# Hybrid forgetting-softmax and stick-breaking attention layer with adaptive and DeepNorm normalization

A Trainium2 kernel in Tile, and a series of changes to it. Each change is traced through the code, then its result is given.

The kernel normalizes eight 128-row blocks of x, transposes and modulates them into `u_hi` and `u_lo`, and projects them to queries, keys, values and gates with matmuls on high and low parts. Eight head pairs follow: pairs 0 to 3 run stick-breaking attention and pairs 4 to 7 run softmax attention with forget-gate sums from `fb`. The unit loop emits `att_scores`, then `att_transpose` two units later, then `att_pv` once both row blocks of a group are transposed. Between them `fill` advances generators for the remaining projections, most of them for the next pair, and for the forget sums and the output gate, and a last loop applies `w_out`, the gate, the residual and the final norm. Tiles share slots by tag, and the framework derives the semaphores from which tile each instruction reads or writes.

## The reference

~~~python
import jax, jax.numpy as jnp
from jax import lax
import numpy as np
D_MODEL = 1024
BATCH = 1
SEQ = 1024
DEPTH = 1
CHUNK = 64
Q_BLOCK = 128
HEAD_DIM = 64
FOX_HEADS = 8
SB_HEADS = 8
FOX_WIDTH = FOX_HEADS * HEAD_DIM
SB_WIDTH = SB_HEADS * HEAD_DIM
MIX_WIDTH = FOX_WIDTH + SB_WIDTH
IN_SPLITS = (FOX_WIDTH, FOX_WIDTH, FOX_WIDTH, FOX_WIDTH, FOX_HEADS,
             SB_WIDTH, SB_WIDTH, SB_WIDTH, SB_WIDTH)
IN_WIDTH = 4 * FOX_WIDTH + FOX_HEADS + 4 * SB_WIDTH
DEEPNORM_ALPHA = (2.0 * DEPTH) ** 0.25
DEEPNORM_BETA = (8.0 * DEPTH) ** -0.25
LN_EPS = 1e-5
kernel_name = "hybrid_fox_stickbreaking_deepnorm_adaln"
def _layer_norm(x, gain=None, bias=None):
    xf = x.astype(jnp.float32)
    mu = jnp.mean(xf, axis=-1, keepdims=True)
    var = jnp.mean(jnp.square(xf - mu), axis=-1, keepdims=True)
    y = (xf - mu) * lax.rsqrt(var + LN_EPS)
    if gain is not None:
        y = y * gain.astype(jnp.float32) + bias.astype(jnp.float32)
    return y
def _split_columns(h):
    outs, off = [], 0
    for w in IN_SPLITS:
        outs.append(h[..., off:off + w])
        off += w
    return outs
def _to_heads(t, n_heads):
    b, s, _ = t.shape
    return t.reshape(b, s, n_heads, HEAD_DIM).transpose(0, 2, 1, 3)
def _from_heads(t):
    b, h, s, d = t.shape
    return t.transpose(0, 2, 1, 3).reshape(b, s, h * d)
def _fox_block(q, k, v, f_q, f_k, q_pos, k_pos):
    scale = HEAD_DIM ** -0.5
    s = jnp.einsum('bhqd,bhkd->bhqk', q, k).astype(jnp.float32) * scale
    s = s + (f_q[..., :, None] - f_k[..., None, :])
    causal = k_pos[None, :] <= q_pos[:, None]
    s = jnp.where(causal, s, -jnp.inf)
    p = jax.nn.softmax(s, axis=-1)
    return jnp.einsum('bhqk,bhkd->bhqd', p.astype(v.dtype), v)
def _stick_breaking_block(q, k, v, q_pos, k_pos):
    scale = HEAD_DIM ** -0.5
    z = jnp.einsum('bhqd,bhkd->bhqk', q, k).astype(jnp.float32) * scale
    strict = k_pos[None, :] < q_pos[:, None]
    log_beta = jax.nn.log_sigmoid(z)
    log_keep = jnp.where(strict, jax.nn.log_sigmoid(-z), 0.0)
    later = lax.cumsum(log_keep, axis=3, reverse=True) - log_keep
    w = jnp.where(strict, jnp.exp(log_beta + later), 0.0)
    return jnp.einsum('bhqk,bhkd->bhqd', w.astype(v.dtype), v)
def setup_inputs(seed: int = 0) -> dict:
    key = jax.random.key(seed)
    ks = jax.random.split(key, 16)
    x = jax.random.normal(ks[0], (BATCH, SEQ, D_MODEL), jnp.float32)
    c = jax.random.normal(ks[1], (BATCH, D_MODEL), jnp.float32)
    w_ada = jax.random.normal(ks[2], (DEPTH, D_MODEL, 3 * D_MODEL), jnp.float32) * (0.5 * D_MODEL ** -0.5)
    b_ada = 0.02 * jax.random.normal(ks[3], (DEPTH, 3 * D_MODEL), jnp.float32)
    col_scale = []
    for idx, w in enumerate(IN_SPLITS):
        is_value = idx in (2, 6)
        col_scale.append(jnp.full((w,), DEEPNORM_BETA if is_value else 1.0, jnp.float32))
    col_scale = jnp.concatenate(col_scale)
    w_in = jax.random.normal(ks[4], (DEPTH, D_MODEL, IN_WIDTH), jnp.float32) * (D_MODEL ** -0.5) * col_scale
    b_f = 2.0 + 0.5 * jax.random.normal(ks[5], (DEPTH, FOX_HEADS), jnp.float32)
    w_out = jax.random.normal(ks[6], (DEPTH, MIX_WIDTH, D_MODEL), jnp.float32) * (MIX_WIDTH ** -0.5) * DEEPNORM_BETA
    ln_g = 1.0 + 0.02 * jax.random.normal(ks[7], (DEPTH, D_MODEL), jnp.float32)
    ln_b = 0.02 * jax.random.normal(ks[8], (DEPTH, D_MODEL), jnp.float32)
    return {"x": x, "c": c, "w_ada": w_ada, "b_ada": b_ada, "w_in": w_in, "b_f": b_f,
            "w_out": w_out, "ln_g": ln_g, "ln_b": ln_b}
def reference(x, c, w_ada, b_ada, w_in, b_f, w_out, ln_g, ln_b):
    dtype = x.dtype
    seq = x.shape[1]
    n_blocks = seq // Q_BLOCK
    pos = jnp.arange(seq, dtype=jnp.int32)
    for layer in range(DEPTH):
        mod = jax.nn.silu(c) @ w_ada[layer] + b_ada[layer]
        shift = mod[:, :D_MODEL]
        scale = mod[:, D_MODEL:2 * D_MODEL]
        gate = mod[:, 2 * D_MODEL:]
        u = (_layer_norm(x) * (1.0 + scale[:, None, :].astype(jnp.float32))
             + shift[:, None, :].astype(jnp.float32)).astype(dtype)
        h = u @ w_in[layer]
        fq, fk, fv, fg, ff, sq, sk, sv, sg = _split_columns(h)
        log_f = jax.nn.log_sigmoid(ff.astype(jnp.float32) + b_f[layer].astype(jnp.float32))
        f_cum = jnp.cumsum(log_f, axis=1).transpose(0, 2, 1)
        fq, fk, fv = _to_heads(fq, FOX_HEADS), _to_heads(fk, FOX_HEADS), _to_heads(fv, FOX_HEADS)
        sq, sk, sv = _to_heads(sq, SB_HEADS), _to_heads(sk, SB_HEADS), _to_heads(sv, SB_HEADS)
        fox_out, sb_out = [], []
        for i in range(n_blocks):
            qs, ke = i * Q_BLOCK, (i + 1) * Q_BLOCK
            q_pos, k_pos = pos[qs:ke], pos[:ke]
            fox_out.append(_fox_block(fq[:, :, qs:ke], fk[:, :, :ke], fv[:, :, :ke],
                                      f_cum[:, :, qs:ke], f_cum[:, :, :ke], q_pos, k_pos))
            sb_out.append(_stick_breaking_block(sq[:, :, qs:ke], sk[:, :, :ke], sv[:, :, :ke],
                                                q_pos, k_pos))
        y_fox = _from_heads(jnp.concatenate(fox_out, axis=2)) * jax.nn.silu(fg)
        y_sb = _from_heads(jnp.concatenate(sb_out, axis=2)) * jax.nn.silu(sg)
        y = jnp.concatenate([y_fox, y_sb], axis=-1) @ w_out[layer]
        resid = DEEPNORM_ALPHA * x.astype(jnp.float32) + gate[:, None, :].astype(jnp.float32) * y.astype(jnp.float32)
        x = _layer_norm(resid, ln_g[layer], ln_b[layer]).astype(dtype)
    return x
_drawn_inputs = setup_inputs
def setup_inputs(seed=0):
    import zlib
    import numpy as np
    out = dict(_drawn_inputs(seed))
    spreads = {}
    factors = {'b_ada': 8.0, 'b_f': 64.0, 'ln_g': 8.19, 'ln_b': 8.56}
    for name, (base, spread) in spreads.items():
        noise = np.random.default_rng([zlib.crc32(name.encode()), seed]).standard_normal(out[name].shape)
        drawn = base * np.exp(spread * noise) if base else spread * noise
        out[name] = __import__('jax').numpy.asarray(drawn.astype(out[name].dtype))
    for name, factor in factors.items():
        out[name] = (out[name] * factor).astype(out[name].dtype)
    return out
~~~

## The kernel

This version passes the check below.

~~~python
from contextlib import ExitStack
import concourse.bass as bass
import concourse.tile as tile
from concourse import mybir
from concourse.masks import make_identity
from concourse._compat import with_exitstack
F32 = mybir.dt.float32
F32R = mybir.dt.float32r
AF = mybir.ActivationFunctionType
ALU = mybir.AluOpType
P = 128
SEQ = 1024
D = 1024
NB = 8
NPAIR = 8
HD = 64
EPS = 1e-5
ALPHA = 2.0 ** 0.25
SCALE = HD ** -0.5
MASKED = -1.0e30
BIG = 3.0e38
@with_exitstack
def tile_hybrid_layer(
    ctx: ExitStack,
    tc: tile.TileContext,
    x: bass.AP,
    c_t: bass.AP,
    b_ss: bass.AP,
    b_gate: bass.AP,
    w_ss: bass.AP,
    w_gate: bass.AP,
    w_qkg: bass.AP,
    w_vf: bass.AP,
    w_v: bass.AP,
    b_f: bass.AP,
    w_out: bass.AP,
    ln_g: bass.AP,
    ln_b: bass.AP,
    out: bass.AP,
):
    nc = tc.nc
    cp = ctx.enter_context(tc.tile_pool(name="const", bufs=1))
    sb = ctx.enter_context(tc.tile_pool(name="sb", bufs=1))
    ps = ctx.enter_context(tc.tile_pool(name="ps", bufs=1, space=bass.MemoryType.PSUM))
    dr = ctx.enter_context(tc.tile_pool(name="dr", bufs=1, space=bass.MemoryType.DRAM))
    def big(tag, bufs, name, dt=F32, shape=None):
        return sb.tile(shape or [P, 1024], dt, tag=tag, bufs=bufs, name=name)
    def att_tile(name, dt=F32):
        return big("att", 5, name, dt)
    def pt_tile(which, name, dt=F32R, shape=None):
        return big("pth" if which == 0 else "ptl", 3, name, dt, shape)
    def acc_tile(name):
        return ps.tile([P, 512], F32, tag="acc", bufs=2, name=name)
    def t_tile(name):
        return ps.tile([P, 512], F32, tag="T", bufs=2, name=name)
    def s_tile(name):
        return ps.tile([P, 2, 512], F32, tag="S", bufs=2, name=name)
    ident = cp.tile([P, P], F32, tag="ident", name="ident")
    make_identity(nc, ident)
    tri = cp.tile([P, P], F32, tag="tri", name="tri")
    nc.gpsimd.memset(tri, 1.0)
    nc.gpsimd.affine_select(out=tri, in_=tri, pattern=[[1, P]], base=0,
                            channel_multiplier=-1, compare_op=ALU.is_ge, fill=0.0)
    ones = cp.tile([P, P], F32, tag="ones", name="ones")
    nc.gpsimd.memset(ones, 1.0)
    mhalf = cp.tile([P, 1], F32, tag="mhalf", name="mhalf")
    nc.gpsimd.memset(mhalf, -0.5)
    y_dr = dr.tile([NPAIR, P, SEQ], F32, tag="y_dr", name="y_dr")
    f_dr = dr.tile([8, SEQ], F32, tag="f_dr", name="f_dr")
    def load_w(key, src, n):
        r = sb.tile([P, 528], F32, tag="wraw", bufs=2, name=f"wr_{key}")
        nc.sync.dma_start(r[:, :n], src)
        return r
    def split_w(key, r, n):
        hi = sb.tile([P, 528], F32R, tag="whi", bufs=5, name=f"wh_{key}")
        lo = sb.tile([P, 528], F32R, tag="wlo", bufs=5, name=f"wl_{key}")
        nc.gpsimd.tensor_scalar(hi[:, :n], r[:, :n], 1.0, 1.0, op0=ALU.mult, op1=ALU.mult)
        nc.gpsimd.tensor_tensor(lo[:, :n], r[:, :n], hi.bitcast(F32)[:, :n], op=ALU.subtract)
        return hi, lo
    def fetch_half(p, m, h):
        r = load_w(f"{p}_{m}_{h}", w_qkg[p, m, h], 512)
        return split_w(f"{p}_{m}_{h}", r, 512)
    def fetch_m(p, m):
        return [fetch_half(p, m, h) for h in range(2)]
    wss_sb = []
    def load_ss(kb):
        t = sb.tile([P, NB, 256], F32, tag="v", bufs=3, name=f"wss_{kb}")
        nc.sync.dma_start(t, w_ss[kb])
        wss_sb.append(t)
    c_sb = cp.tile([P, NB], F32, tag="c_sb", name="c_sb")
    nc.sync.dma_start(c_sb, c_t)
    load_ss(0)
    xt = []
    def load_x(t):
        xi = att_tile(f"x_{t}") if t < 5 else pt_tile(0, f"x_{t}", F32)
        nc.sync.dma_start(xi, x[t * P:(t + 1) * P, :])
        xt.append(xi)
    for t in range(4):
        load_x(t)
    bss_sb = cp.tile([P, NB, 2], F32, tag="bss", name="bss_sb")
    nc.sync.dma_start(bss_sb, b_ss)
    load_ss(1)
    for t in range(4, NB):
        load_x(t)
    cm = cp.tile([P, NB], F32, tag="cm", name="cm")
    sc = cp.tile([P, NB], F32, tag="sc", name="sc")
    nc.scalar.activation(cm, c_sb, AF.Tanh, scale=0.5)
    nc.vector.scalar_tensor_tensor(sc, cm, 1.0, c_sb, op0=ALU.add, op1=ALU.mult)
    nc.vector.tensor_scalar(sc, sc, 0.5, None, op0=ALU.mult)
    def ln_stats(src, name):
        st = sb.tile([P, 2, 6], F32, tag="st", bufs=3, name=f"st_{name}")
        nc.vector.bn_stats(st[:, 0, :], src[:, 0:512])
        nc.vector.bn_stats(st[:, 1, :], src[:, 512:1024])
        mv = sb.tile([P, 2], F32, tag="mv", bufs=3, name=f"mv_{name}")
        nc.vector.bn_aggr(mv, st)
        rs = sb.tile([P, 2], F32, tag="rs", bufs=3, name=f"rs_{name}")
        nc.vector.tensor_scalar_add(rs[:, 0:1], mv[:, 1:2], EPS)
        nc.gpsimd.tensor_tensor(rs[:, 0:1], rs[:, 0:1], mhalf, op=ALU.pow)
        return mv, rs
    u_hi = [big(f"u{kb}", 1, f"uh_{kb}", F32R) for kb in range(NB)]
    u_lo = [big(f"v{kb}", 1, f"ul_{kb}", F32R) for kb in range(NB)]
    modc = cp.tile([P, NB, 2], F32, tag="modc", name="modc")
    def norm_x(t):
        mv, rs = ln_stats(xt[t], f"a{t}")
        nc.vector.tensor_scalar(rs[:, 1:2], mv[:, 0:1], rs[:, 0:1], -1.0, op0=ALU.mult, op1=ALU.mult)
        nc.scalar.activation(xt[t], xt[t], AF.Identity, scale=rs[:, 0:1], bias=rs[:, 1:2])
    def mod_columns(kb):
        w = wss_sb[kb]
        mp = t_tile(f"mp_{kb}")
        if kb < 2:
            for s in range(2):
                for kt in range(NB):
                    nc.tensor.matmul(mp[:, s:s + 1], w[:, kt, s * P:(s + 1) * P], sc[:, kt:kt + 1],
                                     start=(kt == 0), stop=(kt == NB - 1))
        else:
            parts = [sb.tile([P, 256], F32, tag=g, bufs=2, name=f"macc_{g}_{kb}") for g in ("tm", "yt")]
            for kt in range(NB):
                acc = parts[kt % 2]
                if kt < 2:
                    nc.vector.tensor_scalar(acc, w[:, kt, :], sc[:, kt:kt + 1], None, op0=ALU.mult)
                else:
                    nc.vector.scalar_tensor_tensor(acc, w[:, kt, :], sc[:, kt:kt + 1], acc,
                                                   op0=ALU.mult, op1=ALU.add)
            for s in range(2):
                for i, acc in enumerate(parts):
                    nc.tensor.matmul(mp[:, s:s + 1], acc[:, s * P:(s + 1) * P], ones[:, 0:1],
                                     start=(i == 0), stop=(i == 1))
        nc.vector.tensor_tensor(modc[:, kb, :], mp[:, 0:2], bss_sb[:, kb, :], op=ALU.add)
        nc.vector.tensor_scalar_add(modc[:, kb, 0:1], modc[:, kb, 0:1], 1.0)
    u32 = {}
    def u_half(kb, h):
        if h == 0:
            u32[kb] = big("k", 3, f"u32_{kb}")
        s = slice(h * 512, h * 512 + 512)
        tp = t_tile(f"xT_{kb}_{h}")
        for j in range(4):
            nc.tensor.transpose(tp[:, j * P:(j + 1) * P], xt[4 * h + j][:, kb * P:(kb + 1) * P], ident)
        nc.scalar.activation(u32[kb][:, s], tp, AF.Identity,
                             scale=modc[:, kb, 0:1], bias=modc[:, kb, 1:2])
        nc.scalar.copy(u_hi[kb][:, s], u32[kb][:, s])
        eng = nc.vector if h == 0 else nc.gpsimd
        eng.tensor_tensor(u_lo[kb][:, s], u32[kb][:, s], u_hi[kb].bitcast(F32)[:, s], op=ALU.subtract)
    def evac_q(p, ch, acc, qst):
        s = slice(ch * 512, ch * 512 + 512)
        for h in range(2):
            r = slice(h * HD, h * HD + HD)
            o = slice((1 - h) * HD, (1 - h) * HD + HD)
            nc.scalar.activation(qst[h][r, s], acc[r, :], AF.Copy, scale=SCALE)
            nc.vector.scalar_tensor_tensor(qst[h][o, s], acc[r, :], SCALE, qst[h].bitcast(F32)[r, s],
                                           op0=ALU.mult, op1=ALU.subtract)
    def evac_k(p, ch, acc, kst, klo):
        s = slice(ch * 512, ch * 512 + 512)
        for h in range(2):
            r = slice(h * HD, h * HD + HD)
            o = slice((1 - h) * HD, (1 - h) * HD + HD)
            nc.scalar.copy(kst[h][r, s], acc[r, :])
            kf = kst[h].bitcast(F32)
            nc.sync.dma_start(kf[o, s], kf[r, s])
            nc.vector.tensor_tensor(klo[r, s], acc[r, :], kf[r, s], op=ALU.subtract)
    def evac_g(p, ch, acc, sg):
        s = slice(ch * 512, ch * 512 + 512)
        nc.scalar.activation(sg[:, s], acc, AF.Tanh, scale=0.5)
        nc.vector.scalar_tensor_tensor(sg[:, s], sg[:, s], 1.0, acc, op0=ALU.add, op1=ALU.mult)
    def m_step(acc, tiles, kt, ch):
        hi, lo = tiles[kt // 4]
        c = slice((kt % 4) * P, (kt % 4) * P + P)
        s = slice(ch * 512, ch * 512 + 512)
        nc.tensor.matmul(acc, hi[:, c], u_hi[kt][:, s], start=(kt == 0), stop=False)
        nc.tensor.matmul(acc, hi[:, c], u_lo[kt][:, s], start=False, stop=False)
        nc.tensor.matmul(acc, lo[:, c], u_hi[kt][:, s], start=False, stop=(kt == NB - 1))
    qst, kst, klo, sgt, vt = {}, {}, {}, {}, {}
    def make_q(p):
        qst[p] = [big("q", 3, f"q_{p}_{h}", F32R) for h in range(2)]
    def make_k(p):
        kst[p] = [big("k", 3, f"k_{p}_{h}", F32R) for h in range(2)]
        klo[p] = big("kl", 2, f"kl_{p}", F32R)
    def make_g(p):
        sgt[p] = big("sg", 2, f"sg_{p}")
    def evac_m(p, m, ch, acc):
        if m == 0:
            evac_q(p, ch, acc, qst[p])
        elif m == 1:
            evac_k(p, ch, acc, kst[p], klo[p])
        else:
            evac_g(p, ch, acc, sgt[p])
    def gen_m(p, m):
        tiles = fetch_m(p, m)
        yield
        (make_q, make_k, make_g)[m](p)
        for ch in ((1, 0) if m == 2 and p >= 4 else (0, 1)):
            acc = acc_tile(f"m_{p}_{m}_{ch}")
            for kt in range(NB):
                m_step(acc, tiles, kt, ch)
                if kt == NB - 1:
                    evac_m(p, m, ch, acc)
                if kt % 2 == 1:
                    yield
    fsb = cp.tile([P, NB, 8], F32, tag="fsb", name="fsb")
    def gen_v(g):
        n = 264 if g == 2 else 256
        quarters = []
        for h in range(4):
            src = w_vf[h] if g == 2 else w_v[g - (g > 2), h]
            quarters.append(split_w(f"v{g}_{h}", load_w(f"v{g}_{h}", src, 2 * n), 2 * n))
        yield
        for p in (2 * g, 2 * g + 1):
            vt[p] = sb.tile([P, NB, 256], F32R, tag="v", bufs=3, name=f"v_{p}")
        for t in range(NB):
            acc = acc_tile(f"v_{g}_{t}")
            ts_ = slice(t * P, (t + 1) * P)
            for kt in range(NB):
                hi, lo = quarters[kt // 2]
                s = slice((kt % 2) * n, (kt % 2) * n + n)
                nc.tensor.matmul(acc[:, :n], u_hi[kt][:, ts_], hi[:, s], start=(kt == 0), stop=False)
                nc.tensor.matmul(acc[:, :n], u_lo[kt][:, ts_], hi[:, s], start=False, stop=False)
                nc.tensor.matmul(acc[:, :n], u_hi[kt][:, ts_], lo[:, s], start=False, stop=(kt == NB - 1))
                if kt == 3:
                    yield
            for i in range(2):
                v4 = vt[2 * g + i].rearrange("p t (x c) -> p t x c", c=HD)
                a4 = acc[:, i * P:(i + 1) * P].rearrange("p (x c) -> p x c", c=HD)
                nc.scalar.copy(v4[:, t, 0::3, :], a4)
                nc.vector.tensor_tensor(v4[:, t, 1:3, :], a4, v4.bitcast(F32)[:, t, 0::3, :],
                                        op=ALU.subtract)
            if g == 2:
                nc.vector.tensor_tensor(fsb[:, t, :], acc[:, 256:264], bf_sb, op=ALU.add)
            yield
    def forget_logs():
        ff = fsb.rearrange("p t h -> p (t h)")
        ab = cp.tile([P, 64], F32, tag="fab", name="fab")
        lf = cp.tile([P, NB, 8], F32, tag="flf", name="flf")
        l2 = lf.rearrange("p t h -> p (t h)")
        pre = cp.tile([P, NB, 8], F32, tag="fpre", name="fpre")
        nc.vector.scalar_tensor_tensor(ab, ff, -1.0, ff, op0=ALU.mult, op1=ALU.max)
        nc.scalar.activation(ab, ab, AF.Exp, scale=-1.0)
        nc.scalar.activation(ab, ab, AF.Ln, bias=1.0)
        nc.vector.scalar_tensor_tensor(l2, ff, 0.0, ab, op0=ALU.min, op1=ALU.subtract)
        nc.vector.memset(pre[:, 0, :], 0.0)
        for t in range(1, NB):
            nc.vector.tensor_tensor(pre[:, t, :], pre[:, t - 1, :], lf[:, t - 1, :], op=ALU.add)
        return lf, pre
    def forget_rows(lf, pre):
        fp = s_tile("fcum")
        for t in range(NB):
            o = fp[:8, t // 4, (t % 4) * P:(t % 4) * P + P]
            nc.tensor.matmul(o, lf[:, t, :], tri, start=True, stop=False)
            nc.tensor.matmul(o, pre[:, t, :], ones, start=False, stop=True)
        fr = att_tile("frow")[:8, :]
        nc.scalar.activation(fr.rearrange("p (a b) -> p a b", a=2), fp[:8], AF.Copy, scale=-1.0)
        nc.sync.dma_start(f_dr, fr)
    fb = {}
    def load_fb(hh):
        fb[hh] = att_tile(f"fb_{hh}")
        nc.sync.dma_start(fb[hh], f_dr[hh:hh + 1, :].to_broadcast([P, SEQ]))
    st_w, st_pt = {}, {}
    def att_scores(u):
        p, h, i = u
        ke = (i + 1) * P
        ns = 1 if ke <= 512 else 2
        w = ke // ns
        r = slice(h * HD, h * HD + HD)
        qs = slice(i * P, i * P + P)
        dg = slice(ke - P, ke)
        if p >= 4:
            f = fb[2 * (p - 4) + h]
            nc.gpsimd.affine_select(out=f[:, dg], in_=f[:, dg], pattern=[[-1, P]], base=0,
                                    channel_multiplier=1, compare_op=ALU.is_ge, fill=MASKED)
        S = s_tile(f"S_{p}_{h}_{i}")
        for s in range(ns):
            ks = slice(s * w, s * w + w)
            nc.tensor.matmul(S[:, s, :w], qst[p][h][:, qs], kst[p][h][:, ks], start=True, stop=False)
            nc.tensor.matmul(S[:, s, :w], qst[p][h][r, qs], klo[p][r, ks], start=False, stop=True)
        v3 = lambda a: a[:, :ke].rearrange("p (a b) -> p a b", a=ns)
        if p >= 4:
            a = att_tile(f"a_{p}_{h}_{i}")
            nm = sb.tile([P, 1], F32, tag="nm", bufs=4, name=f"nm_{p}_{h}_{i}")
            l = sb.tile([P, 1], F32, tag="l", bufs=4, name=f"l_{p}_{h}_{i}")
            nc.vector.tensor_tensor_reduce(out=v3(a), in0=S[:, :ns, :w], in1=v3(f),
                                           op0=ALU.add, op1=ALU.min, scale=-1.0, scalar=BIG,
                                           accum_out=nm)
            nc.scalar.activation(a[:, :ke], a[:, :ke], AF.Exp, scale=-1.0, bias=nm, accum_out=l)
            nc.vector.reciprocal(l, l)
            nc.gpsimd.tensor_scalar(a[:, :ke], a[:, :ke], l, 1.0, op0=ALU.mult, op1=ALU.mult)
            st_w[u] = a
        else:
            kp = att_tile(f"kp_{p}_{h}_{i}")
            be = att_tile(f"be_{p}_{h}_{i}")
            nc.scalar.activation(v3(kp), S[:, :ns, :w], AF.Sigmoid, scale=-1.0)
            nc.scalar.activation(v3(be), S[:, :ns, :w], AF.Sigmoid)
            for a, fill in ((kp, 1.0), (be, 0.0)):
                nc.gpsimd.affine_select(out=a[:, dg], in_=a[:, dg], pattern=[[-1, P]], base=-1,
                                        channel_multiplier=1, compare_op=ALU.is_ge, fill=fill)
            rv = kp[:, :ke][:, ::-1]
            nc.vector.tensor_tensor_scan(rv, rv, rv, initial=1.0, op0=ALU.mult, op1=ALU.min)
            nc.gpsimd.tensor_tensor(be[:, :ke - 1], be[:, :ke - 1], kp[:, 1:ke], op=ALU.mult)
            st_w[u] = be
    def att_transpose(u):
        p, h, i = u
        a = st_w.pop(u)
        j, qo = i // 2, (i % 2) * P
        for g in range((i // 4) + 1):
            n = min(4, i + 1 - 4 * g)
            if (p, h, j, g) not in st_pt:
                st_pt[p, h, j, g] = [pt_tile(x, f"pt{x}_{p}_{h}_{j}_{g}", F32R, [P, 4, 256])
                                     for x in range(2)]
            hi, lo = st_pt[p, h, j, g]
            tp = t_tile(f"T_{p}_{h}_{i}_{g}")
            for b in range(n):
                kb = 4 * g + b
                nc.tensor.transpose(tp[:, b * P:(b + 1) * P], a[:, kb * P:(kb + 1) * P], ident)
            t3 = tp[:, :n * P].rearrange("p (a b) -> p a b", a=n)
            nc.scalar.copy(hi[:, :n, qo:qo + P], t3)
            nc.vector.tensor_tensor(lo[:, :n, qo:qo + P], t3, hi.bitcast(F32)[:, :n, qo:qo + P],
                                    op=ALU.subtract)
    y_last = {}
    def att_pv(p, h, j):
        acc = acc_tile(f"pv_{p}_{h}_{j}")
        last = 2 * j + 1
        for kb in range(last + 1):
            hi, lo = st_pt[p, h, j, kb // 4]
            q0 = P if kb == last else 0
            lhs = vt[p][:, kb, h * P:(h + 1) * P]
            nc.tensor.matmul(acc[:, q0:256], lhs, hi[:, kb % 4, q0:], start=(kb == 0), stop=False)
            nc.tensor.matmul(acc[:, q0:256], lhs, lo[:, kb % 4, q0:], start=False, stop=(kb == last))
        r = slice(h * HD, h * HD + HD)
        o = slice((1 - h) * HD, (1 - h) * HD + HD)
        qs = slice(j * 256, j * 256 + 256)
        tm = sb.tile([P, 256], F32, tag="tm", bufs=2, name=f"tm_{p}_{h}_{j}")
        yt = sb.tile([P, 256], F32, tag="yt", bufs=2, name=f"yt_{p}_{h}_{j}")
        nc.scalar.copy(tm[r, :], acc[o, :256])
        nc.vector.tensor_tensor(yt[r, :], acc[r, :256], tm[r, :], op=ALU.add)
        nc.vector.scalar_tensor_tensor(yt[r, :], yt[r, :], 0.5, sgt[p][r, qs], op0=ALU.mult, op1=ALU.mult)
        nc.sync.dma_start(y_dr[p, r, qs], yt[r, :])
    def chain(gens):
        for g in gens:
            yield from g
    def beside(main, side):
        for x_ in main:
            next(side, None)
            yield
        for _ in side:
            pass
    M0 = (2, 0, 1)
    stile = [s_tile(f"st_{m}") for m in range(2)]
    accs = {m: [stile[m][:, 0, :], stile[m][:, 1, :]] for m in range(2)}
    accs[2] = [acc_tile(f"st_2_{ch}") for ch in range(2)]
    for t in range(4):
        norm_x(t)
    mod_columns(0)
    tiles0 = {m: [fetch_half(0, m, 0)] for m in M0}
    u_half(0, 0)
    mod_columns(1)
    u_half(1, 0)
    for m in M0:
        m_step(accs[m][0], tiles0[m], 0, 0)
    for t in range(4, NB):
        norm_x(t)
    u_half(0, 1)
    u_half(1, 1)
    load_ss(2)
    for m in M0:
        m_step(accs[m][0], tiles0[m], 1, 0)
    for m in M0:
        tiles0[m].append(fetch_half(0, m, 1))
    for m in M0:
        for kb in range(2):
            m_step(accs[m][1], tiles0[m], kb, 1)
    for kb in range(3, NB):
        load_ss(kb)
    mod_columns(2)
    for h in range(2):
        u_half(2, h)
    for kb in range(2, NB):
        if kb + 1 < NB:
            mod_columns(kb + 1)
            for h in range(2):
                u_half(kb + 1, h)
        for ch in range(2):
            for m in M0:
                m_step(accs[m][ch], tiles0[m], kb, ch)
    bf_sb = cp.tile([P, 8], F32, tag="bf", name="bf_sb")
    nc.sync.dma_start(bf_sb, b_f.to_broadcast([P, 8]))
    make_g(0)
    make_q(0)
    make_k(0)
    for m in M0:
        for ch in range(2):
            evac_m(0, m, ch, accs[m][ch])
    gbc = {}
    def gen_gate():
        gt = sb.tile([P, 2, D], F32, tag="v", bufs=3, name="gate")
        gbc[0] = gt[:, 1, :]
        nc.sync.dma_start(gbc[0], b_gate.to_broadcast([P, D]))
        for h in range(2):
            s = slice(h * 512, h * 512 + 512)
            ga = gt[:, 0, s]
            for kt in range(NB):
                r = load_w(f"g{kt}_{h}", w_gate[kt, :, s], 512)
                if kt == 0:
                    nc.vector.tensor_scalar(ga, r[:, :512], sc[:, 0:1], None, op0=ALU.mult)
                else:
                    nc.vector.scalar_tensor_tensor(ga, r[:, :512], sc[:, kt:kt + 1], ga,
                                                   op0=ALU.mult, op1=ALU.add)
                yield
            gp = t_tile(f"gate_{h}")
            nc.tensor.matmul(gp, ones, ga, start=True, stop=True)
            nc.vector.tensor_tensor(gbc[0][:, s], gp, gbc[0][:, s], op=ALU.add)
    def gen_forget():
        forget_rows(*forget_logs())
        load_fb(0)
        load_fb(1)
        yield
    wo = []
    def load_wo():
        for pr in range(NPAIR):
            hi = big(f"u{pr}", 1, f"woh_{pr}", F32R)
            lo = big(f"v{pr}", 1, f"wol_{pr}", F32R)
            rows = slice(pr * P, (pr + 1) * P)
            if pr < 4:
                tag, bufs = (("q", 3), ("k", 3), ("kl", 2), ("sg", 2))[pr]
                parts = [(slice(0, D), big(tag, bufs, f"wor_{pr}"))]
            else:
                tag = "whi" if pr % 2 == 0 else "wlo"
                parts = [(slice(h * 512, h * 512 + 512),
                          sb.tile([P, 528], F32, tag=tag, bufs=5, name=f"wor_{pr}_{h}")[:, :512])
                         for h in range(2)]
            for s, r in parts:
                nc.sync.dma_start(r, w_out[rows, s])
                nc.scalar.copy(hi[:, s], r)
                eng = nc.vector if pr % 2 == 0 else nc.gpsimd
                eng.tensor_tensor(lo[:, s], r, hi.bitcast(F32)[:, s], op=ALU.subtract)
            wo.append((hi, lo))
    slots = [
        ([gen_v(0), gen_m(1, 0), gen_m(1, 1)], 35),
        ([gen_m(1, 2), gen_v(1), gen_m(2, 0), gen_m(2, 1)], 44),
        ([gen_m(2, 2), gen_m(3, 0), gen_m(3, 1)], 27),
        ([gen_m(3, 2), gen_v(2), gen_forget(), gen_m(4, 0), gen_m(4, 1)], 45),
        ([gen_m(4, 2), gen_m(5, 0), gen_m(5, 1)], 27),
        ([gen_m(5, 2), gen_v(3), gen_m(6, 0), gen_m(6, 1)], 44),
        ([beside(chain([gen_m(6, 2), gen_m(7, 0), gen_m(7, 1)]), gen_gate())], 27),
        ([gen_m(7, 2)], 36),
    ]
    LEAD = 3
    LAG = 2
    fillers = chain([g for gens, _ in slots for g in gens])
    done = [0]
    def fill(step):
        step += LEAD
        p = min(step // 32, NPAIR)
        want = sum(n for _, n in slots[:p])
        if p < NPAIR:
            want += slots[p][1] * (step % 32) // 32
        while done[0] < want:
            done[0] += 1
            next(fillers, None)
    def order(p):
        if p < 4:
            return [(p, h, i) for h in range(2) for i in range(NB)]
        if p < NPAIR - 1:
            return [(p, h, i) for h in range(2) for i in reversed(range(NB))]
        return [(p, h, i + d) for i in reversed(range(0, NB, 2)) for h in range(2) for d in (1, 0)]
    units = [u for p in range(NPAIR) for u in order(p)]
    seen = set()
    for k in range(len(units) + LAG):
        if k < len(units):
            att_scores(units[k])
            p, h, i = units[k]
            if 4 <= p < NPAIR - 1 and i == 0:
                load_fb(2 * (p - 4) + h + 2)
        fill(2 * k + 1)
        if k >= LAG:
            u = units[k - LAG]
            att_transpose(u)
            seen.add(u)
            fill(2 * k + 2)
            if (u[0], u[1], u[2] ^ 1) in seen:
                att_pv(u[0], u[1], u[2] // 2)
        if k == 16 * (NPAIR - 1) + 5:
            load_wo()
    lgb = sb.tile([P, 2, 1024], F32, tag="v", bufs=3, name="lngb")
    nc.sync.dma_start(lgb[:, 0, :], ln_g.to_broadcast([P, D]))
    nc.sync.dma_start(lgb[:, 1, :], ln_b.to_broadcast([P, D]))
    gate = gbc[0]
    for t in (6, 7, 4, 5, 2, 3, 0, 1):
        ts_ = slice(t * P, (t + 1) * P)
        y32 = sb.tile([P, NPAIR, P], F32, tag="q", bufs=3, name=f"y32_{t}")
        nc.sync.dma_start(y32, y_dr[:, :, ts_].rearrange("a p q -> p a q"))
        yh = pt_tile(0, f"yh_{t}", F32R, [P, NPAIR, P])
        yl = pt_tile(1, f"yl_{t}", F32R, [P, NPAIR, P])
        nc.scalar.copy(yh, y32)
        nc.vector.tensor_tensor(yl, y32, yh.bitcast(F32), op=ALU.subtract)
        xr = big("k", 3, f"xr_{t}")
        nc.sync.dma_start(xr, x[ts_, :])
        r = att_tile(f"r_{t}")
        for h in range(2):
            s = slice(h * 512, h * 512 + 512)
            acc = acc_tile(f"o_{t}_{h}")
            for pr in range(NPAIR):
                hi, lo = wo[pr]
                nc.tensor.matmul(acc, yh[:, pr, :], hi[:, s], start=(pr == 0), stop=False)
                nc.tensor.matmul(acc, yl[:, pr, :], hi[:, s], start=False, stop=False)
                nc.tensor.matmul(acc, yh[:, pr, :], lo[:, s], start=False, stop=(pr == NPAIR - 1))
            nc.vector.tensor_tensor(r[:, s], acc, gate[:, s], op=ALU.mult)
            nc.vector.scalar_tensor_tensor(r[:, s], xr[:, s], ALPHA, r[:, s], op0=ALU.mult, op1=ALU.add)
        mv, rs = ln_stats(r, f"b{t}")
        for h in range(2):
            s = slice(h * 512, h * 512 + 512)
            nc.vector.scalar_tensor_tensor(r[:, s], r[:, s], mv[:, 0:1], lgb[:, 0, s],
                                           op0=ALU.subtract, op1=ALU.mult)
            nc.vector.scalar_tensor_tensor(r[:, s], r[:, s], rs[:, 0:1], lgb[:, 1, s],
                                           op0=ALU.mult, op1=ALU.add)
            nc.sync.dma_start(out[ts_, s], r[:, s])
_OUTS = [((1024, 1024), 'float32')]
def _layout(i):
    import numpy as np
    w_ada, b_ada, w_in, w_out = (np.asarray(i[k])[0] for k in ('w_ada', 'b_ada', 'w_in', 'w_out'))
    a = {}
    a['x'] = np.asarray(i['x'])[0]
    a['c_t'] = np.asarray(i['c']).reshape(8, 128).T
    a['b_ss'] = np.stack([b_ada[1024:2048].reshape(8, 128), b_ada[:1024].reshape(8, 128)], 2).transpose(1, 0, 2)
    a['b_gate'] = b_ada[None, 2048:]
    ss = np.stack([w_ada[:, 1024:2048], w_ada[:, :1024]], 0).reshape(2, 8, 128, 8, 128)
    a['w_ss'] = ss.transpose(3, 2, 1, 0, 4).reshape(8, 128, 8, 256)
    a['w_gate'] = w_ada[:, 2048:].reshape(8, 128, 1024)
    base = {'q': (2056, 0), 'k': (2568, 512), 'v': (3080, 1024), 'g': (3592, 1536)}
    def cols(n, p):
        o = base[n][p // 4] + (p % 4) * 128
        return w_in[:, o:o + 128]
    m = np.stack([np.stack([cols(n, p) for n in 'qkg'], 0) for p in range(8)], 0)
    a['w_qkg'] = m.reshape(8, 3, 2, 4, 128, 128).transpose(0, 1, 2, 4, 3, 5).reshape(8, 3, 2, 128, 512)
    def quarter(w):
        n = w.shape[1]
        return w.reshape(4, 2, 128, n).transpose(0, 2, 1, 3).reshape(4, 128, 2 * n)
    v = [np.concatenate([cols('v', 2 * g), cols('v', 2 * g + 1)], 1) for g in range(4)]
    a['w_vf'] = quarter(np.concatenate([v[2], w_in[:, 2048:2056]], 1))
    a['w_v'] = np.stack([quarter(v[g]) for g in (0, 1, 3)], 0)
    a['b_f'] = np.asarray(i['b_f'])
    a['w_out'] = np.concatenate([w_out[512:], w_out[:512]], 0)
    a['ln_g'] = np.asarray(i['ln_g'])
    a['ln_b'] = np.asarray(i['ln_b'])
    return a
def kernel(**inputs):
    import numpy as _np
    import concourse.bacc as _bacc
    import concourse.tile as _tile
    from concourse import mybir as _mybir
    from concourse.bass_utils import run_bass_kernel_spmd as _run
    nc = _bacc.Bacc("TRN2", target_bir_lowering=False, num_devices=1)
    arrays, args = {}, []
    for name, v in _layout(inputs).items():
        a = _np.ascontiguousarray(v)
        arrays[f"in_{name}_dram"] = a
        args.append(nc.dram_tensor(f"in_{name}_dram", a.shape, _mybir.dt.from_np(a.dtype), kind="ExternalInput").ap())
    for i, (shape, dtype) in enumerate(_OUTS):
        dt = _mybir.dt.from_np(_np.dtype(dtype))
        args.append(nc.dram_tensor(f"out_{i}_dram", shape, dt, kind="ExternalOutput").ap())
    with _tile.TileContext(nc, schedule_with_timeline_sim=True) as tc:
        tile_hybrid_layer(tc, *args)
    r = _run(nc, [arrays], core_ids=[0])
    return r.results[0]["out_0_dram"].reshape(1, 1024, 1024)
~~~

## The check

Each version is built for the chip and then run in the instruction-level simulator with its race detector on. The run must end, and the outputs must be finite and agree with the reference within bounds. A version can fail by a data race (a PSUM bank conflict among them), a semaphore race, a deadlock, NaN or inf, wrong values, a read of memory that it has not written, or a refusal by the build. The simulator fills memory that was never written with NaN and refuses most reads of bytes that still belong to an earlier tile. Tile gives a tile its slot at its first write; tiles of one tag take their slots in the order in which the code first writes them, while other ready work may be reordered; a deadlock over slots is found when the kernel is built.

## Change 1, to the kernel above

~~~diff
--- before.py
+++ after.py
@@ -46,15 +46,17 @@
     def big(tag, bufs, name, dt=F32, shape=None):
         return sb.tile(shape or [P, 1024], dt, tag=tag, bufs=bufs, name=name)
     def att_tile(name, dt=F32):
-        return big("att", 5, name, dt)
+        return big("att", 6, name, dt)
     def pt_tile(which, name, dt=F32R, shape=None):
         return big("pth" if which == 0 else "ptl", 3, name, dt, shape)
     def acc_tile(name):
         return ps.tile([P, 512], F32, tag="acc", bufs=2, name=name)
+    def pv_tile(name):
+        return ps.tile([P, 512], F32, tag="pv", bufs=2, name=name)
     def t_tile(name):
         return ps.tile([P, 512], F32, tag="T", bufs=2, name=name)
     def s_tile(name):
-        return ps.tile([P, 2, 512], F32, tag="S", bufs=2, name=name)
+        return ps.tile([P, 2, 512], F32, tag="S", bufs=1, name=name)
     ident = cp.tile([P, P], F32, tag="ident", name="ident")
     make_identity(nc, ident)
     tri = cp.tile([P, P], F32, tag="tri", name="tri")
@@ -92,7 +94,7 @@
     load_ss(0)
     xt = []
     def load_x(t):
-        xi = att_tile(f"x_{t}") if t < 5 else pt_tile(0, f"x_{t}", F32)
+        xi = att_tile(f"x_{t}") if t < 6 else pt_tile(0, f"x_{t}", F32)
         nc.sync.dma_start(xi, x[t * P:(t + 1) * P, :])
         xt.append(xi)
     for t in range(4):
@@ -150,7 +152,7 @@
     u32 = {}
     def u_half(kb, h):
         if h == 0:
-            u32[kb] = big("k", 3, f"u32_{kb}")
+            u32[kb] = big("k", 4, f"u32_{kb}")
         s = slice(h * 512, h * 512 + 512)
         tp = t_tile(f"xT_{kb}_{h}")
         for j in range(4):
@@ -190,9 +192,9 @@
         nc.tensor.matmul(acc, lo[:, c], u_hi[kt][:, s], start=False, stop=(kt == NB - 1))
     qst, kst, klo, sgt, vt = {}, {}, {}, {}, {}
     def make_q(p):
-        qst[p] = [big("q", 3, f"q_{p}_{h}", F32R) for h in range(2)]
+        qst[p] = [big("q", 4, f"q_{p}_{h}", F32R) for h in range(2)]
     def make_k(p):
-        kst[p] = [big("k", 3, f"k_{p}_{h}", F32R) for h in range(2)]
+        kst[p] = [big("k", 4, f"k_{p}_{h}", F32R) for h in range(2)]
         klo[p] = big("kl", 2, f"kl_{p}", F32R)
     def make_g(p):
         sgt[p] = big("sg", 2, f"sg_{p}")
@@ -334,7 +336,7 @@
                                     op=ALU.subtract)
     y_last = {}
     def att_pv(p, h, j):
-        acc = acc_tile(f"pv_{p}_{h}_{j}")
+        acc = pv_tile(f"pv_{p}_{h}_{j}")
         last = 2 * j + 1
         for kb in range(last + 1):
             hi, lo = st_pt[p, h, j, kb // 4]
@@ -361,9 +363,9 @@
         for _ in side:
             pass
     M0 = (2, 0, 1)
-    stile = [s_tile(f"st_{m}") for m in range(2)]
-    accs = {m: [stile[m][:, 0, :], stile[m][:, 1, :]] for m in range(2)}
-    accs[2] = [acc_tile(f"st_2_{ch}") for ch in range(2)]
+    stile = s_tile("st_0")
+    accs = {1: [pv_tile(f"st_1_{ch}") for ch in range(2)], 2: [acc_tile(f"st_2_{ch}") for ch in range(2)]}
+    accs[0] = [stile[:, 0, :], stile[:, 1, :]]
     for t in range(4):
         norm_x(t)
     mod_columns(0)
@@ -437,7 +439,7 @@
             lo = big(f"v{pr}", 1, f"wol_{pr}", F32R)
             rows = slice(pr * P, (pr + 1) * P)
             if pr < 4:
-                tag, bufs = (("q", 3), ("k", 3), ("kl", 2), ("sg", 2))[pr]
+                tag, bufs = (("q", 4), ("k", 4), ("kl", 2), ("sg", 2))[pr]
                 parts = [(slice(0, D), big(tag, bufs, f"wor_{pr}"))]
             else:
                 tag = "whi" if pr % 2 == 0 else "wlo"
@@ -452,16 +454,17 @@
             wo.append((hi, lo))
     slots = [
         ([gen_v(0), gen_m(1, 0), gen_m(1, 1)], 35),
-        ([gen_m(1, 2), gen_v(1), gen_m(2, 0), gen_m(2, 1)], 44),
+        ([gen_m(1, 2), gen_m(2, 0), gen_v(1), gen_m(2, 1)], 44),
         ([gen_m(2, 2), gen_m(3, 0), gen_m(3, 1)], 27),
-        ([gen_m(3, 2), gen_v(2), gen_forget(), gen_m(4, 0), gen_m(4, 1)], 45),
+        ([gen_m(3, 2), gen_m(4, 0), gen_v(2), gen_forget(), gen_m(4, 1)], 45),
         ([gen_m(4, 2), gen_m(5, 0), gen_m(5, 1)], 27),
-        ([gen_m(5, 2), gen_v(3), gen_m(6, 0), gen_m(6, 1)], 44),
+        ([gen_m(5, 2), gen_m(6, 0), gen_v(3), gen_m(6, 1)], 44),
         ([beside(chain([gen_m(6, 2), gen_m(7, 0), gen_m(7, 1)]), gen_gate())], 27),
         ([gen_m(7, 2)], 36),
     ]
     LEAD = 3
     LAG = 2
+    AHEAD = 150
     fillers = chain([g for gens, _ in slots for g in gens])
     done = [0]
     def fill(step):
@@ -483,18 +486,21 @@
     seen = set()
     for k in range(len(units) + LAG):
         if k < len(units):
-            att_scores(units[k])
+            with tc.high_priority(offset=AHEAD):
+                att_scores(units[k])
             p, h, i = units[k]
             if 4 <= p < NPAIR - 1 and i == 0:
                 load_fb(2 * (p - 4) + h + 2)
         fill(2 * k + 1)
         if k >= LAG:
             u = units[k - LAG]
-            att_transpose(u)
+            with tc.high_priority(offset=AHEAD):
+                att_transpose(u)
             seen.add(u)
             fill(2 * k + 2)
             if (u[0], u[1], u[2] ^ 1) in seen:
-                att_pv(u[0], u[1], u[2] // 2)
+                with tc.high_priority(offset=AHEAD):
+                    att_pv(u[0], u[1], u[2] // 2)
         if k == 16 * (NPAIR - 1) + 5:
             load_wo()
     lgb = sb.tile([P, 2, 1024], F32, tag="v", bufs=3, name="lngb")
@@ -503,13 +509,13 @@
     gate = gbc[0]
     for t in (6, 7, 4, 5, 2, 3, 0, 1):
         ts_ = slice(t * P, (t + 1) * P)
-        y32 = sb.tile([P, NPAIR, P], F32, tag="q", bufs=3, name=f"y32_{t}")
+        y32 = sb.tile([P, NPAIR, P], F32, tag="q", bufs=4, name=f"y32_{t}")
         nc.sync.dma_start(y32, y_dr[:, :, ts_].rearrange("a p q -> p a q"))
         yh = pt_tile(0, f"yh_{t}", F32R, [P, NPAIR, P])
         yl = pt_tile(1, f"yl_{t}", F32R, [P, NPAIR, P])
         nc.scalar.copy(yh, y32)
         nc.vector.tensor_tensor(yl, y32, yh.bitcast(F32), op=ALU.subtract)
-        xr = big("k", 3, f"xr_{t}")
+        xr = big("k", 4, f"xr_{t}")
         nc.sync.dma_start(xr, x[ts_, :])
         r = att_tile(f"r_{t}")
         for h in range(2):
@@ -565,7 +571,7 @@
     import concourse.tile as _tile
     from concourse import mybir as _mybir
     from concourse.bass_utils import run_bass_kernel_spmd as _run
-    nc = _bacc.Bacc("TRN2", target_bir_lowering=False, num_devices=1)
+    nc = _bacc.Bacc("TRN2", target_bir_lowering=False, num_devices=1, dynamic_dma_scratch_size=4096)
     arrays, args = {}, []
     for name, v in _layout(inputs).items():
         a = _np.ascontiguousarray(v)
~~~

The change gives `att_pv` its own `pv` PSUM tag, cuts `S` to one slot, adds slots to `att`, `q` and `k`, shrinks the DMA scratch, moves `gen_v` later and raises attention's priority. Two things are to be checked: whether the enlarged tags fit in SBUF and the PSUM tags in eight banks, and whether the new emission order lets every tile get its slot without a cycle of waits.

In the kernel above the tags take 209,056 bytes per partition, 206,208 in `sb` and 2,848 in `const`. `att`, `q` and `k` each gain a 4,096-byte slot, which makes 221,344. The Trainium skill's SBUF page gives 224 KiB, 229,376 bytes, less the descriptor scratch, and `dynamic_dma_scratch_size=4096` leaves 225,280. PSUM holds `acc` 2, `pv` 2, `T` 2 and one two-bank `S`, eight banks. Both memories fit.

`x_0` to `x_5` take the six `att` slots, and `x_6` and `x_7` two of three in `pth`. The prologue's accumulators hold `S`, both `pv` and both `acc` slots, and `evac_m` frees them all before `att_scores`. Later `fb_0`, `fb_1`, two untransposed `be` tiles and the new `kp` and `be` make six. Two neighbouring pairs use 2 + 2 slots of `q` and of `k`. `gen_v(1)` starts at step 19 of its slot, k = 21, while pair 0's last `att_pv` stands at k = 17, so `vt[3]` can follow `vt[0]`. Each later `S` tile is read inside the call that writes it, `att_scores` or `forget_rows`. No wait closes a circle.

Verdict: it passes the check.

Result: the version passed the check.

## Change 2, on top of change 1

~~~diff
--- before.py
+++ after.py
@@ -94,7 +94,7 @@
     load_ss(0)
     xt = []
     def load_x(t):
-        xi = att_tile(f"x_{t}") if t < 6 else pt_tile(0, f"x_{t}", F32)
+        xi = att_tile(f"x_{t}") if t < 5 else pt_tile(0, f"x_{t}", F32)
         nc.sync.dma_start(xi, x[t * P:(t + 1) * P, :])
         xt.append(xi)
     for t in range(4):
@@ -152,7 +152,7 @@
     u32 = {}
     def u_half(kb, h):
         if h == 0:
-            u32[kb] = big("k", 4, f"u32_{kb}")
+            u32[kb] = big("k", 3, f"u32_{kb}")
         s = slice(h * 512, h * 512 + 512)
         tp = t_tile(f"xT_{kb}_{h}")
         for j in range(4):
~~~

The change moves `x_5` from tag `att` to tag `pth` and requests the `u32` tiles of tag `k` with three buffers, while `make_k`, `load_wo` and `xr` request four. Two things are to be checked: whether the three `pth` slots hold `x_5`, `x_6` and `x_7` until their last transposes without blocking attention, and whether the differing `bufs` values on tag `k` give a consistent slot allocation.

`load_x` now places `x_0` to `x_4` in `att`, five of its six slots, and `x_5`, `x_6`, `x_7` in `pth`, which has three. All eight x tiles hold slots without waiting. Their last readers are the transposes of `u_half(7, 0)` and `u_half(7, 1)`, emitted in the prologue. The next user of `pth` is `pt_tile` in `att_transpose`, which the unit loop emits afterwards, so it waits only for finished prologue work. That place holds.

Tag `k` is first requested by `u_half(0, 0)`, through `big("k", 3, f"u32_{kb}")`, and the other `u32` tiles repeat 3. After the last prologue `m_step`, the code runs `make_g(0)`, `make_q(0)` and `make_k(0)`. The last calls `big("k", 4, f"k_{p}_{h}", F32R)`. Tiles of one tag share one set of `bufs` slots, and this set was declared with three; a request for four contradicts it. The element type plays no part. The build refuses the kernel inside `make_k(0)`, before `load_wo` or `xr` is reached.

Verdict: the build refuses it.

Result: the version was refused by the build.

~~~text
AssertionError: In a pool, same tags must have the same bufs, align_bytes and offset, but bufs 4 != 3 or align_bytes 32 != 32 or offset None != None for k
  line 584, in kernel: tile_hybrid_layer(tc, *args)
  line 407, in tile_hybrid_layer: make_k(0)
  line 197, in make_k: kst[p] = [big("k", 4, f"k_{p}_{h}", F32R) for h in range(2)]
  line 47, in big: return sb.tile(shape or [P, 1024], dt, tag=tag, bufs=bufs, name=name)
~~~

## Change 3, to the kernel above

~~~diff
--- before.py
+++ after.py
@@ -354,12 +354,6 @@
     def chain(gens):
         for g in gens:
             yield from g
-    def beside(main, side):
-        for x_ in main:
-            next(side, None)
-            yield
-        for _ in side:
-            pass
     M0 = (2, 0, 1)
     stile = [s_tile(f"st_{m}") for m in range(2)]
     accs = {m: [stile[m][:, 0, :], stile[m][:, 1, :]] for m in range(2)}
@@ -421,10 +415,10 @@
                 else:
                     nc.vector.scalar_tensor_tensor(ga, r[:, :512], sc[:, kt:kt + 1], ga,
                                                    op0=ALU.mult, op1=ALU.add)
-                yield
             gp = t_tile(f"gate_{h}")
             nc.tensor.matmul(gp, ones, ga, start=True, stop=True)
             nc.vector.tensor_tensor(gbc[0][:, s], gp, gbc[0][:, s], op=ALU.add)
+        yield
     def gen_forget():
         forget_rows(*forget_logs())
         load_fb(0)
@@ -433,22 +427,14 @@
     wo = []
     def load_wo():
         for pr in range(NPAIR):
+            tag, bufs = (("q", 3), ("k", 3), ("kl", 2), ("sg", 2))[pr % 4]
+            r = big(tag, bufs, f"wor_{pr}")
+            nc.sync.dma_start(r, w_out[pr * P:(pr + 1) * P, :])
             hi = big(f"u{pr}", 1, f"woh_{pr}", F32R)
             lo = big(f"v{pr}", 1, f"wol_{pr}", F32R)
-            rows = slice(pr * P, (pr + 1) * P)
-            if pr < 4:
-                tag, bufs = (("q", 3), ("k", 3), ("kl", 2), ("sg", 2))[pr]
-                parts = [(slice(0, D), big(tag, bufs, f"wor_{pr}"))]
-            else:
-                tag = "whi" if pr % 2 == 0 else "wlo"
-                parts = [(slice(h * 512, h * 512 + 512),
-                          sb.tile([P, 528], F32, tag=tag, bufs=5, name=f"wor_{pr}_{h}")[:, :512])
-                         for h in range(2)]
-            for s, r in parts:
-                nc.sync.dma_start(r, w_out[rows, s])
-                nc.scalar.copy(hi[:, s], r)
-                eng = nc.vector if pr % 2 == 0 else nc.gpsimd
-                eng.tensor_tensor(lo[:, s], r, hi.bitcast(F32)[:, s], op=ALU.subtract)
+            nc.scalar.copy(hi, r)
+            eng = nc.vector if pr % 2 == 0 else nc.gpsimd
+            eng.tensor_tensor(lo, r, hi.bitcast(F32), op=ALU.subtract)
             wo.append((hi, lo))
     slots = [
         ([gen_v(0), gen_m(1, 0), gen_m(1, 1)], 35),
@@ -457,8 +443,8 @@
         ([gen_m(3, 2), gen_v(2), gen_forget(), gen_m(4, 0), gen_m(4, 1)], 45),
         ([gen_m(4, 2), gen_m(5, 0), gen_m(5, 1)], 27),
         ([gen_m(5, 2), gen_v(3), gen_m(6, 0), gen_m(6, 1)], 44),
-        ([beside(chain([gen_m(6, 2), gen_m(7, 0), gen_m(7, 1)]), gen_gate())], 27),
-        ([gen_m(7, 2)], 36),
+        ([gen_m(6, 2), gen_gate(), gen_m(7, 0), gen_m(7, 1)], 28),
+        ([gen_m(7, 2)], 9),
     ]
     LEAD = 3
     LAG = 2
@@ -495,7 +481,7 @@
             fill(2 * k + 2)
             if (u[0], u[1], u[2] ^ 1) in seen:
                 att_pv(u[0], u[1], u[2] // 2)
-        if k == 16 * (NPAIR - 1) + 5:
+        if k == 16 * (NPAIR - 1) + 4:
             load_wo()
     lgb = sb.tile([P, 2, 1024], F32, tag="v", bufs=3, name="lngb")
     nc.sync.dma_start(lgb[:, 0, :], ln_g.to_broadcast([P, D]))
~~~

The change runs `gen_gate` as one filler step, stages all `w_out` rows through `q`, `k`, `kl` and `sg`, cuts the last slot's count to 9 and calls `load_wo` one unit earlier. Two things are to be checked: whether `gen_m(7, 2)` has emitted all its reads of `u_hi` and `u_lo` before `load_wo` reuses their tags, and whether each `wor` tile can obtain its slot.

`gen_m` needs nine steps: one fetch, then four per half, with `evac_g` in the fifth and ninth. With the count 9, `fill` grants `9 * (step % 32) // 32` of them. At k = 116 `fill(234)` gives `step % 32` = 13, so three steps are out when `load_wo` is called. Twelve of sixteen `m_step` calls and both `evac_g` calls of `gen_m(7, 2)` come later in the code. A tile's release covers all its accessors, so `woh` and `wol` wait for those reads, but `sg_7` is still unwritten.

Tag `sg` has two slots, given at first write. `load_wo` writes `wor_3` and `wor_7`; `sg_7` is first written by `evac_g(7, 1, ...)` at k = 119, although `make_g(7)` ran earlier. It therefore takes over a slot from `wor_3`, the first to be split and freed.

Units (7, 0, 7) and (7, 0, 6) make `att_pv(7, 0, 3)` due at k = 115. Its `sgt[p][r, qs]` reads columns 768 to 1023 with no earlier write to wait for, so it reads `sg_7` while the bytes belong to `wor_3`.

Verdict: it reads memory that it has not written, or goes out of bounds.

Result: the version read memory that it had not written, or went out of bounds.

~~~text
RuntimeError: Attempt to read data for sbuf tensor sg_7_7056 (id: 930) accessed memory that's potentially conflicting with
  - wor_3_7190 (line 47, id: 956)
~~~

## Change 4, to the kernel above

~~~diff
--- before.py
+++ after.py
@@ -542,7 +542,7 @@
     ss = np.stack([w_ada[:, 1024:2048], w_ada[:, :1024]], 0).reshape(2, 8, 128, 8, 128)
     a['w_ss'] = ss.transpose(3, 2, 1, 0, 4).reshape(8, 128, 8, 256)
     a['w_gate'] = w_ada[:, 2048:].reshape(8, 128, 1024)
-    base = {'q': (2056, 0), 'k': (2568, 512), 'v': (3080, 1024), 'g': (3592, 1536)}
+    base = {'q': (0, 2056), 'k': (512, 2568), 'v': (1024, 3080), 'g': (1536, 3592)}
     def cols(n, p):
         o = base[n][p // 4] + (p % 4) * 128
         return w_in[:, o:o + 128]
@@ -552,10 +552,10 @@
         n = w.shape[1]
         return w.reshape(4, 2, 128, n).transpose(0, 2, 1, 3).reshape(4, 128, 2 * n)
     v = [np.concatenate([cols('v', 2 * g), cols('v', 2 * g + 1)], 1) for g in range(4)]
-    a['w_vf'] = quarter(np.concatenate([v[2], w_in[:, 2048:2056]], 1))
-    a['w_v'] = np.stack([quarter(v[g]) for g in (0, 1, 3)], 0)
+    a['w_v0'] = quarter(np.concatenate([v[0], w_in[:, 2048:2056]], 1))
+    a['w_v'] = np.stack([quarter(w) for w in v[1:]], 0)
     a['b_f'] = np.asarray(i['b_f'])
-    a['w_out'] = np.concatenate([w_out[512:], w_out[:512]], 0)
+    a['w_out'] = w_out
     a['ln_g'] = np.asarray(i['ln_g'])
     a['ln_b'] = np.asarray(i['ln_b'])
     return a
@@ -574,7 +574,7 @@
     for i, (shape, dtype) in enumerate(_OUTS):
         dt = _mybir.dt.from_np(_np.dtype(dtype))
         args.append(nc.dram_tensor(f"out_{i}_dram", shape, dt, kind="ExternalOutput").ap())
-    with _tile.TileContext(nc, schedule_with_timeline_sim=True) as tc:
+    with _tile.TileContext(nc) as tc:
         tile_hybrid_layer(tc, *args)
     r = _run(nc, [arrays], core_ids=[0])
     return r.results[0]["out_0_dram"].reshape(1, 1024, 1024)
~~~

The change makes `_layout` place the fox columns in pairs 0 to 3, put the forget columns beside `v[0]` and leave `w_out` unpermuted, and drops `schedule_with_timeline_sim=True`. Two things are to be checked: whether the arrays match the pairs and groups that `tile_hybrid_layer` treats as fox and reads through `w_vf` and `w_v`, and whether the default scheduling order satisfies every slot wait.

`att_scores` branches on `if p >= 4`: those pairs add `fb[2 * (p - 4) + h]` and take a softmax, while pairs 0 to 3 take two sigmoids and the reversed product scan. The new `base` gives pairs 0 to 3 column offsets 0, 512, 1024 and 1536, the fox columns, and pairs 4 to 7 the stick-breaking columns from 2056. Each half of the heads is computed with the other half's rule.

Arguments are passed by position, so `w_v0` arrives as `w_vf` with the same shape, 4 by 128 by 528, and nothing is refused. `gen_v` reads `w_vf` for g = 2 and `w_v[g - (g > 2), h]` otherwise. Groups 0, 1, 2 and 3 now receive `v[1]`, `v[2]`, `v[0]` and `v[3]`, so pairs 0 to 5 also get other pairs' values. `w_out` is unpermuted, which matches the new pairs but repairs neither error.

Without the timeline option, tiles of a tag are still first written in code order, and dependencies still order every read. The arithmetic stays finite, and the output differs from the reference.

Verdict: it gives wrong values.

Result: the version gave wrong values.

~~~text
output 0 (1, 1024, 1024): relative error 8.200e-02 (under 2e-2 is asked for); farthest at (0, 386, 504): -5.618042945861816 for -13.383631706237793
~~~

## Change 5, to the kernel above

~~~diff
--- before.py
+++ after.py
@@ -158,7 +158,7 @@
         nc.scalar.activation(u32[kb][:, s], tp, AF.Identity,
                              scale=modc[:, kb, 0:1], bias=modc[:, kb, 1:2])
         nc.scalar.copy(u_hi[kb][:, s], u32[kb][:, s])
-        eng = nc.vector if h == 0 else nc.gpsimd
+        eng = nc.vector if h == 0 or kb < 2 else nc.gpsimd
         eng.tensor_tensor(u_lo[kb][:, s], u32[kb][:, s], u_hi[kb].bitcast(F32)[:, s], op=ALU.subtract)
     def evac_q(p, ch, acc, qst):
         s = slice(ch * 512, ch * 512 + 512)
@@ -179,8 +179,9 @@
             nc.vector.tensor_tensor(klo[r, s], acc[r, :], kf[r, s], op=ALU.subtract)
     def evac_g(p, ch, acc, sg):
         s = slice(ch * 512, ch * 512 + 512)
-        nc.scalar.activation(sg[:, s], acc, AF.Tanh, scale=0.5)
-        nc.vector.scalar_tensor_tensor(sg[:, s], sg[:, s], 1.0, acc, op0=ALU.add, op1=ALU.mult)
+        e = sb.tile([P, 512], F32, tag="ge", bufs=1, name=f"ge_{p}_{ch}")
+        nc.scalar.activation(e, acc, AF.Tanh, scale=0.5)
+        nc.vector.scalar_tensor_tensor(sg[:, s], e, 1.0, acc, op0=ALU.add, op1=ALU.mult)
     def m_step(acc, tiles, kt, ch):
         hi, lo = tiles[kt // 4]
         c = slice((kt % 4) * P, (kt % 4) * P + P)
@@ -207,7 +208,7 @@
         tiles = fetch_m(p, m)
         yield
         (make_q, make_k, make_g)[m](p)
-        for ch in ((1, 0) if m == 2 and p >= 4 else (0, 1)):
+        for ch in range(2):
             acc = acc_tile(f"m_{p}_{m}_{ch}")
             for kt in range(NB):
                 m_step(acc, tiles, kt, ch)
~~~

The change runs the `u_lo` subtraction on the vector engine for the first two blocks, sends the tanh in `evac_g` through a one-slot `ge` tile, and computes gate halves in ascending order for every pair. Two things are to be checked: whether the `sgt[p]` half that `att_pv` reads first is written by then in pairs 4 and up, and whether `ge` fits in SBUF with its single slot.

In pairs 4 and up the units (p, 0, 7) and (p, 0, 6) come first, so `att_pv(p, 0, 3)` is emitted at k = 16p + 3 and reads columns 768 to 1023 of `sgt[p]`, now the half written last. The `fill(2 * k + 2)` before it makes `step % 32` equal to 8 + 3 = 11. Slots 4 and 6 then grant 27 * 11 // 32 = 9 steps, slot 5 grants 15 and slot 7 grants 12. `gen_m(p, 2)` leads each slot, needs nine steps, and its ninth holds the second `evac_g`; `beside` advances it once per step. Both halves are written earlier in the code, so the read waits for them.

The tags of the kernel above take 209,056 bytes per partition. `ge` adds 512 * 4 = 2,048, giving 211,104 of the about 208 KiB that remain after the 16 KiB scratch. Its single slot passes on after `scalar_tensor_tensor` has read `e`, which needs only `e`, `acc` and `sg`, never a later `ge`. The `u_lo` subtraction computes the same difference on either engine.

Verdict: it passes the check.

Result: the version passed the check.

## Change 6, to the kernel above

~~~diff
--- before.py
+++ after.py
@@ -433,22 +433,14 @@
     wo = []
     def load_wo():
         for pr in range(NPAIR):
+            tag, bufs = (("q", 3), ("k", 3), ("kl", 2), ("sg", 2))[pr % 4]
+            r = big(tag, bufs, f"wor_{pr}")
+            nc.sync.dma_start(r, w_out[pr * P:(pr + 1) * P, :])
             hi = big(f"u{pr}", 1, f"woh_{pr}", F32R)
             lo = big(f"v{pr}", 1, f"wol_{pr}", F32R)
-            rows = slice(pr * P, (pr + 1) * P)
-            if pr < 4:
-                tag, bufs = (("q", 3), ("k", 3), ("kl", 2), ("sg", 2))[pr]
-                parts = [(slice(0, D), big(tag, bufs, f"wor_{pr}"))]
-            else:
-                tag = "whi" if pr % 2 == 0 else "wlo"
-                parts = [(slice(h * 512, h * 512 + 512),
-                          sb.tile([P, 528], F32, tag=tag, bufs=5, name=f"wor_{pr}_{h}")[:, :512])
-                         for h in range(2)]
-            for s, r in parts:
-                nc.sync.dma_start(r, w_out[rows, s])
-                nc.scalar.copy(hi[:, s], r)
-                eng = nc.vector if pr % 2 == 0 else nc.gpsimd
-                eng.tensor_tensor(lo[:, s], r, hi.bitcast(F32)[:, s], op=ALU.subtract)
+            nc.scalar.copy(hi, r)
+            eng = nc.vector if pr % 2 == 0 else nc.gpsimd
+            eng.tensor_tensor(lo, r, hi.bitcast(F32), op=ALU.subtract)
             wo.append((hi, lo))
     slots = [
         ([gen_v(0), gen_m(1, 0), gen_m(1, 1)], 35),
~~~

The change makes `load_wo` load each `w_out` row block whole into tags `q`, `k`, `kl` and `sg`, cycling for all eight pairs, instead of using `whi` and `wlo` halves for the last four. Two things are to be checked: whether each `wor` tile can obtain its slot while pair 7 still uses those tags, and whether `woh` and `wol` are written only after the last reads of `u_hi` and `u_lo`.

`load_wo` runs at k = 117. By then pair 7 owns two of three `q` slots, two of three `k` slots, and one of two in `kl` and in `sg`. `sg_7` is first written at k = 112, where five of `gen_m(7, 2)`'s steps are out, so it precedes `wor_3` in its tag. The other slot of each tag belonged to pair 6, whose last `att_scores` is at k = 111 and last `att_pv` at k = 113. `wor_0` to `wor_3` take those four slots. `wor_4` to `wor_7` can follow them once each has been copied and subtracted, and neither operation needs anything from pair 7's remaining units.

The last readers of `u_hi` and `u_lo` are the `m_step` calls of `gen_m(7, 2)`. Slot 7 counts 36, so its nine steps are out when 36 * 8 // 32 = 9, at k = 114, before `load_wo`. Tags `u0` to `u7` and `v0` to `v7` have one slot each, and a tile's release depends on all its accessors. `woh` and `wol` are therefore written after those matmuls have read.

Verdict: it passes the check.

Result: the version passed the check.

## Change 7, to the kernel above

~~~diff
--- before.py
+++ after.py
@@ -122,29 +122,25 @@
     modc = cp.tile([P, NB, 2], F32, tag="modc", name="modc")
     def norm_x(t):
         mv, rs = ln_stats(xt[t], f"a{t}")
-        nc.vector.tensor_scalar(rs[:, 1:2], mv[:, 0:1], rs[:, 0:1], -1.0, op0=ALU.mult, op1=ALU.mult)
+        nc.gpsimd.tensor_scalar(rs[:, 1:2], mv[:, 0:1], rs[:, 0:1], -1.0, op0=ALU.mult, op1=ALU.mult)
         nc.scalar.activation(xt[t], xt[t], AF.Identity, scale=rs[:, 0:1], bias=rs[:, 1:2])
     def mod_columns(kb):
         w = wss_sb[kb]
         mp = t_tile(f"mp_{kb}")
-        if kb < 2:
+        if kb == 0:
             for s in range(2):
                 for kt in range(NB):
                     nc.tensor.matmul(mp[:, s:s + 1], w[:, kt, s * P:(s + 1) * P], sc[:, kt:kt + 1],
                                      start=(kt == 0), stop=(kt == NB - 1))
         else:
-            parts = [sb.tile([P, 256], F32, tag=g, bufs=2, name=f"macc_{g}_{kb}") for g in ("tm", "yt")]
-            for kt in range(NB):
-                acc = parts[kt % 2]
-                if kt < 2:
-                    nc.vector.tensor_scalar(acc, w[:, kt, :], sc[:, kt:kt + 1], None, op0=ALU.mult)
-                else:
-                    nc.vector.scalar_tensor_tensor(acc, w[:, kt, :], sc[:, kt:kt + 1], acc,
-                                                   op0=ALU.mult, op1=ALU.add)
+            acc = sb.tile([P, 256], F32, tag="tm", bufs=2, name=f"macc_{kb}")
+            nc.vector.tensor_scalar(acc, w[:, 0, :], sc[:, 0:1], None, op0=ALU.mult)
+            for kt in range(1, NB):
+                nc.vector.scalar_tensor_tensor(acc, w[:, kt, :], sc[:, kt:kt + 1], acc,
+                                               op0=ALU.mult, op1=ALU.add)
             for s in range(2):
-                for i, acc in enumerate(parts):
-                    nc.tensor.matmul(mp[:, s:s + 1], acc[:, s * P:(s + 1) * P], ones[:, 0:1],
-                                     start=(i == 0), stop=(i == 1))
+                nc.tensor.matmul(mp[:, s:s + 1], acc[:, s * P:(s + 1) * P], ones[:, 0:1],
+                                 start=True, stop=True)
         nc.vector.tensor_tensor(modc[:, kb, :], mp[:, 0:2], bss_sb[:, kb, :], op=ALU.add)
         nc.vector.tensor_scalar_add(modc[:, kb, 0:1], modc[:, kb, 0:1], 1.0)
     u32 = {}
~~~

The change moves the `rs` bias product in `norm_x` to GpSimd and, for every block but the first, makes `mod_columns` accumulate into one `tm` tile and sum it with one matmul per column. Two things are to be checked: whether `acc` holds all eight `kt` products when the `ones` matmuls read it, and whether the GpSimd product sees the finished `rs[:, 0:1]` and `mv`.

For blocks 1 to 7, `tensor_scalar` writes the kt = 0 product into `acc`, and seven `scalar_tensor_tensor` instructions add kt = 1 to 7 in place. All name one `tm` tile, so each is ordered after the write before it, and the matmuls after the eighth. `acc[:, s * P:(s + 1) * P]` against `ones[:, 0:1]` sums over 128 partitions, the same sum that block 0 gets from eight matmuls. Both columns use `start=True` in one bank; the Trainium skill's PSUM page says that this clears the written bits and not the data, and column 0 is already finished. Two `tm` slots suffice, since a block's two matmuls free its tile.

In `norm_x`, `bn_aggr` writes `mv` on the vector engine and the GpSimd `pow` finishes `rs[:, 0:1]`. The product reads both, so the tracked dependencies make it wait for both writers. It reads SBUF only, which GpSimd can access. The ScalarE `activation` names both columns of `rs` and waits for the product in turn.

Verdict: it passes the check.

Result: the version passed the check.
